# A change to a kernel

A Trainium2 kernel in Tile. Each change is traced through the code before it is run; then its result is given, and at the end why.

## The inputs

From the reference program:

~~~python
D_MODEL = 1024
BATCH = 1
SEQ = 512
DEPTH = 2
CHUNK = 64
EPS = 1e-6
NEG_INF = -1e30
Q_BLOCK = 128
N_MIXERS = 4
GROUP_W = D_MODEL // N_MIXERS
D_MIX = N_MIXERS * GROUP_W
HEAD_DIM = 64
POOL_WINDOWS = (2, 4, 8, 16)
N_POOL_GROUPS = len(POOL_WINDOWS)
POOL_GROUP = GROUP_W // N_POOL_GROUPS
CA_HEADS = GROUP_W // HEAD_DIM
CA_LEFT_CHUNKS = 8
CA_MAX_REL = 256
CA_REL_SIZE = CHUNK + CA_MAX_REL
SA_HEADS = GROUP_W // HEAD_DIM
IDX_HEADS = 8
IDX_DIM = 64
TOPK_MAX = 256
MLA_HEADS = 4
MLA_NOPE = 64
MLA_ROPE = 32
MLA_V = GROUP_W // MLA_HEADS
Q_LORA = 256
KV_LORA = 128
ROPE_BASE = 10000.0
T5_BUCKETS = 32
T5_MAX_DIST = 128
D_FF = -(-8 * D_MODEL // (3 * 256)) * 256
IN_NAMES = tuple(n for n, _ in IN_SPLITS)
IN_OFFSETS = tuple(int(o) for o in np.cumsum([w for _, w in IN_SPLITS])[:-1])
IN_WIDTH = sum(w for _, w in IN_SPLITS)
GRID_W = 64
CTX_LEN = 256
N_MIXERS_2 = 2
N_HEADS = 16
N_KV_HEADS = 4
HEAD_DIM_2 = D_MODEL // N_HEADS
Q_DIM = N_HEADS * HEAD_DIM_2
def setup_inputs(seed=0):
    out = dict(first_inputs(seed))
    for name, value in second_inputs(seed + 1).items():
        if name != "x":
            out[name + "_2"] = value
    return out
def setup_inputs(seed=0):
    import zlib
    import numpy as np
    out = dict(_drawn_inputs(seed))
    spreads = {}
    factors = {'mla_g_cq': 5.983,
     'mla_g_ckv': 3.073,
     'ctx_2': 3.291,
     'norm_mix_2': 7.325,
     'norm_ffn_2': 3.524,
     'attn_q_norm_2': 8.0,
     'attn_k_norm_2': 8.0,
     'moe_b_rg_2': 7.864,
     'moe_b_re_2': 6.267,
     'final_norm_2': 2.816}
    for name, (base, spread) in spreads.items():
        noise = np.random.default_rng([zlib.crc32(name.encode()), seed]).standard_normal(out[name].shape)
        drawn = base * np.exp(spread * noise) if base else spread * noise
        out[name] = jnp.asarray(drawn.astype(out[name].dtype))
    for name, factor in factors.items():
        out[name] = (out[name] * factor).astype(out[name].dtype)
    return out
~~~

## The kernel

This version passes the check below. Parts that the changes do not touch are left out, as marked.

~~~python
import math
from contextlib import ExitStack
import numpy as np
import concourse.bass as bass
import concourse.tile as tile
from concourse import mybir
from concourse.bass import ds
from concourse._compat import with_exitstack
from concourse.masks import make_identity
F32 = mybir.dt.float32
F32R = mybir.dt.float32r
BF16 = mybir.dt.bfloat16
I32 = mybir.dt.int32
AF = mybir.ActivationFunctionType
OP = mybir.AluOpType
AX = mybir.AxisListType
PSUM = bass.MemoryType.PSUM
P = 128
S = 512
D = 1024
KB = D // P
DFF = 2816
EPS = 1e-6
NEG = -1e30
BIG = 1e30
GONE = -3e38
# ... lines 27 to 76 left out
def t5_buckets():
    rel = 127 - np.arange(640)
    n = np.abs(rel)
    nf = np.maximum(n, 1).astype(np.float32)
    large = 8 + (np.log(nf / np.float32(8)) / np.float32(math.log(16.0)) * np.float32(8)).astype(np.int32)
    large = np.minimum(large, 15)
    return np.where(rel > 0, 16, 0) + np.where(n < 8, n, large)
PARAMS = (("g_mix", 16), ("g_ffn", 16), ("g_final", 8), ("norm_mix_2", 16),
          ("norm_ffn_2", 16), ("final_norm_2", 8), ("g_group", 16), ("b_mod", 96), ("b_mod_2", 96), ("pool_scale", 4),
          ("mla_g_cq", 4), ("mla_g_ckv", 2), ("qk_norm", 4))
COL = {n: sum(r for _, r in PARAMS[:i]) for i, (n, _) in enumerate(PARAMS)}
N_COLS = sum(r for _, r in PARAMS)
OUT_SHAPE = (D, S)
@with_exitstack
def trunk_kernel(ctx: ExitStack, tc: tile.TileContext, A, out, parts=("a0", "a1", "b0", "b1"), ffn=True, probe=None):
    nc = tc.nc
    V, SC, G, T, SP = nc.vector, nc.scalar, nc.gpsimd, nc.tensor, nc.sync
    const = ctx.enter_context(tc.tile_pool(name="const", bufs=1))
    small = ctx.enter_context(tc.tile_pool(name="small", bufs=3))
    ident = const.tile([P, P], F32, name="ident")
    make_identity(nc, ident)
    ones = const.tile([P, P], F32, name="ones")
    V.memset(ones, 1.0)
    rstd2 = const.tile([P, 8], F32, name="rstd2")
    carry = ctx.enter_context(ExitStack())
    ctx_raw = carry.enter_context(tc.tile_pool(name="carry", bufs=1, side="right")).tile([P, 4, 256], F32, name="ctx_raw")
    X = [const.tile([P, S], F32, name=f"x{k}") for k in range(KB)]
    pc = const.tile([P, N_COLS], F32, name="pc")
    SC.dma_start(pc, A["p_cols"])
    def col(name, j, n=1):
        return pc[:, COL[name] + j:COL[name] + j + n]
    def rsqrt(v, n, tag="rs_y"):
        y = small.tile([P, 16], F32, name=tag)[:, :n]
        t = small.tile([P, 16], F32, name="rs_t")[:, :n]
        g = small.tile([P, 16], F32, name="rs_h")[:, :n]
        V.tensor_scalar(t.bitcast(I32), v.bitcast(I32), 1, None, op0=OP.arith_shift_right)
        V.tensor_scalar(y.bitcast(I32), t.bitcast(I32), -1, 0x5F3759DF, op0=OP.mult, op1=OP.add)
        V.tensor_tensor(out=g, in0=y, in1=v, op=OP.mult)
# ... lines 115 to 119 left out
        return y
    class Chain:
        def __init__(self):
            self.prev = None
        def __call__(self, out_, **kw):
            i = T.matmul(out_, **kw)
            if self.prev is not None:
                behind_(i, self.prev, "sums that share a bank")
            self.prev = i
    def token_rstd(bank, sqs, inv, nt=4, tag="rs_y"):
        b = bank()
        mm = Chain()
        v = small.tile([P, 16], F32, name="rs_v")[:, :nt]
        for c, ts in enumerate((sqs[:-1], sqs[-1:])):
            for i in range(nt):
                for j, sq in enumerate(ts):
                    mm(b[:, 4 * c + i:4 * c + i + 1], lhsT=sq[:, i * P:(i + 1) * P], rhs=ones[:, 0:1],
                       start=j == 0, stop=j == len(ts) - 1)
            s_ = b[:, 4 * c:4 * c + nt]
            if c == 0:
                V.tensor_scalar(v, s_, inv, EPS, op0=OP.mult, op1=OP.add)
            else:
                V.scalar_tensor_tensor(out=v, in0=s_, scalar=inv, in1=v, op0=OP.mult, op1=OP.add)
        token_rstd.last = mm.prev
        return rsqrt(v, nt, tag)
    def bcast_cols(bank, r, nt=4):
        b = bank()
        for i in range(nt):
            T.matmul(b[:, i * P:(i + 1) * P], lhsT=r[:, i:i + 1].to_broadcast([P, P]), rhs=ident,
                     start=True, stop=True)
        return b
    def split(hi, lo, src):
        SC.copy(hi, src)
        V.tensor_tensor(out=lo, in0=src, in1=hi.bitcast(F32), op=OP.subtract)
    def gemm(out_, whi, wlo, rh, rl, kb, cols=None, rcols=slice(None)):
        n, last = 0, 3 * kb - 1
        for k in range(kb):
            a = whi[:, k] if cols is None else whi[:, k, cols]
            b = wlo[:, k] if cols is None else wlo[:, k, cols]
            for (l, r) in ((a, rh[k]), (a, rl[k]), (b, rh[k])):
                T.matmul(out_, lhsT=l, rhs=r[:, rcols], start=n == 0, stop=n == last)
                n += 1
    acc = None
    def squares(tp, xs, n=S, gain=None):
        own = 2 if acc is None else 1
        sqs = []
        for k in range(KB):
            sq = tp.tile([P, S], F32, name="sq", tag="t")[:, :n] if k >= own or acc is None else acc()[:, :n]
            SC.activation(sq, xs[k][:, :n], AF.Square, scale=1.0 if gain is None else gain[:, k:k + 1])
            if k >= own and k < KB - 1:
                a = sqs[k % own]
                (V if gain is not None or (k % 2 if own == 2 else k >= KB - 3) else G).tensor_tensor(out=a, in0=a, in1=sq, op=OP.add)
            else:
                sqs.append(sq)
            yield sqs
    def norm_rstd(bank, tp, xs, n=S):
        for sqs in squares(tp, xs, n):
            pass
        return token_rstd(bank, sqs, 1.0 / D, n // P)
    def modulate(bank, tp, hp, xs, gain, shift, n=S, rstd=None):
        nt = n // P
        rb = bcast_cols(bank, norm_rstd(bank, tp, xs, n) if rstd is None else rstd, nt)
        hi = [hp.tile([P, S], F32R, name="h", tag="h")[:, :n] for _ in range(KB)]
        lo = [hp.tile([P, S], F32R, name="h", tag="h")[:, :n] for _ in range(KB)]
        for k in range(KB):
            t = tp.tile([P, S], F32, name="ht", tag="t")[:, :n]
# ... lines 186 to 197 left out
    def mod_tile(key):
        mods[key] = const.tile([P, 48], F32, name="mod" + key)
    def behind_(i, prev, why):
        tc.add_manual_dep(i.ins, prev.ins.name,
                          mybir.DependencyInfo(mybir.DependencyClass.NoSync, mybir.DependencyReason.DATA), reason=why)
    def mod_blocks(mp, key, blocks, per=1, after=None):
# ... lines 204 to 206 left out
        if cond not in crow:
            crow.clear()
            crow[cond] = crp.tile([P, D], F32, name="crow", tag="crow")
# ... lines 210 to 214 left out
        for j in blocks:
            if (j - j0) % per == 0:
                t = mp.tile([P, per, D], F32, name="mw", tag="mw")
# ... lines 218 to 223 left out
        V.tensor_tensor(out=mods[key][:, j0:j + 1], in0=mods[key][:, j0:j + 1], in1=col(bias, 48 * l + j0, j + 1 - j0),
                        op=OP.add)
    def gain_col(key, ch, name, j):
        g = const.tile([P, 8], F32, name=f"gc_{key}{ch}")
        V.scalar_tensor_tensor(out=g, in0=mods[key][:, ch * 8:ch * 8 + 8], scalar=1.0, in1=col(name, j, 8),
                               op0=OP.add, op1=OP.mult)
        return g
    def first_block():
        nonlocal crp
        es = ExitStack()
        with es:
            pool = lambda name, bufs, **kw: es.enter_context(tc.tile_pool(name=name, bufs=bufs, **kw))
# ... lines 236 to 241 left out
            acc = lambda: tp.tile([P, S], F32, name="p", tag="p", bufs=3)
            def banks(tag, bufs):
                return lambda: ps.tile([P, S], F32, name="ps_" + tag, tag=tag, bufs=bufs)
            gbank, sbank, tbank, obank, mbank = (
                banks("g", 2), banks("s", 3), banks("t", 1), banks("o", 1), banks("m", 1))
            tmp = lambda: tp.tile([P, S], F32, name="t", tag="t")
            keep = lambda name, dt=F32: p1.tile([P, S], dt, name=name, tag=name)
            mod_tile("a0"); mod_tile("a1"); mod_tile("b0"); mod_tile("b1"); mod_tile("bc")
            with tc.tile_pool(name="init", bufs=8) as init:
# ... lines 251 to 259 left out
            zt = lambda dt=F32: zp.tile([P, S], dt, name="z", tag="z")
            rope = p1.tile([P, S], F32, name="rope")
            SP.dma_start(rope[64:128], A["k_rope1"])
            swap = p1.tile([P, 32], F32, name="swap")
            SP.dma_start(swap[64:96], A["k_swap"][0:32, 0:32])
            ict = p1.tile([P, 2, 16], F32, name="ict")
            SP.dma_start(ict, A["k_ic"].rearrange("b p t -> p b t"))
            iwt = p1.tile([P, 2], F32, name="iwt")
            SP.dma_start(iwt, A["k_iw"])
            wpl = p1.tile([P, 2, P], F32, name="wpool")
            V.memset(wpl, 0.0)
            def toeplitz(src, name):
                b = p1.tile([P, 4, S], F32, name=name, tag="toep")
                SP.dma_start(b, bass.AP(tensor=src.tensor, offset=src.offset, ap=[[1, P], [640, 4], [1, S]]))
                G.memset(b[0:64, :, 0:64], NEG)
                return b
            def wsplit(src, n=P, kb=KB):
                wh = wp.tile([P, KB, P], F32R, name="wh", tag="wh")
                wlo = wp.tile([P, KB, P], F32R, name="wl", tag="wl")
                split(wh[:, :kb, :n], wlo[:, :kb, :n], src)
                return wh, wlo
            ctx_t = []
            def ctx_norm():
                xs = []
                for k in range(KB):
# ... lines 285 to 288 left out
                    ctx_t.append(zp.tile([P, S], F32R, name="y", tag="y", bufs=4) if k < 4 else keep(f"sq{k - 4}", F32R))
# ... lines 290 to 298 left out
            def ctx_kv():
                wq = A["attn_w_qkv_2"][0].rearrange("(k p) n -> p k n", p=P)
                for c in range(2):
                    r = ring.tile([P, KB, 256], F32, name="raw", tag="raw")
                    SP.dma_start(r, wq[:, :, 1024 + 256 * c:1280 + 256 * c])
                    for j in range(2):
                        wh, wlo = wsplit(r[:, :, j * P:(j + 1) * P])
                        b = gbank()
                        gemm(b[:, :256], wh, wlo, [t[:, 256:] for t in ctx_t], [t[:, :256] for t in ctx_t], KB)
                        SC.copy(ctx_raw[:, 2 * c + j], b[:, :256])
            def layer(l):
# ... lines 310 to 317 left out
                LOW, HIGH = slice(0, 64), slice(64, 128)
                def zchunk(c0, n):
                    r = ring.tile([P, KB, 256], F32, name="raw", tag="raw")
                    SP.dma_start(r[:, :, :n], wl[:, :, c0:c0 + n])
                    return r
                def zblock(raw, c, n=P, rc=slice(None), w=S):
                    wh, wlo = wsplit(raw[:, :, c:c + n], n)
                    b = gbank()
                    gemm(b[:n, :w], wh, wlo, hi, lo, KB, cols=slice(0, n), rcols=rc)
                    return b
                def stack_q(b, rows, scale, w=S, t=None, h=LOW):
                    if t is None:
                        t = zt(F32R)
                    o = HIGH if h == LOW else LOW
                    if scale == 1.0:
                        SC.copy(t[h, :w], b[rows, :w])
                        V.tensor_tensor(out=t[o, :w], in0=b[rows, :w], in1=t[h, :w].bitcast(F32), op=OP.subtract)
                    else:
                        SC.mul(t[h, :w], b[rows, :w], scale)
                        V.scalar_tensor_tensor(out=t[o, :w], in0=b[rows, :w], scalar=scale,
                                               in1=t[h, :w].bitcast(F32), op0=OP.mult, op1=OP.subtract)
                    return t
                def stack_k(b, rows, kh, kl, h=LOW):
                    SC.copy(kh[0:64], b[rows])
                    SC.copy(kh[64:128], b[rows])
                    V.tensor_tensor(out=kl[h], in0=b[rows], in1=kh[h].bitcast(F32), op=OP.subtract)
                def scores(b, w, qs, q0, kh, kl, h=LOW):
                    T.matmul(b[:, :w], lhsT=qs[:, q0:q0 + P], rhs=kh[:, :w], start=True, stop=False)
                    T.matmul(b[:, :w], lhsT=qs[h, q0:q0 + P], rhs=kl[h, :w], start=False, stop=True)
                r = ring.tile([P, KB, 256], F32, name="raw", tag="raw")
# ... lines 348 to 367 left out
                iw = small.tile([P, 3, 8], F32, name="iw", bufs=2)
# ... lines 369 to 385 left out
                sv = p1.tile([P, 256], F32, name="sv")
                SC.copy(sv, b[:, :256])
                isc = {}
                for i in (1, 2, 3):
                    w = P * (i + 1)
                    acc = p1.tile([P, w], F32, name=f"iacc{i}")
                    for h in range(8):
                        b = sbank()
                        scores(b, w, iq[h], (i - 1) * P, ikh, ikl)
                        rl = tp.tile([P, S], F32, name="rl", tag="rl", bufs=2)
# ... lines 396 to 406 left out
                def attend(score, vf, bias, scale):
                    y, todo, behind = [], [], []
                    def turn():
                        p, w, pts = todo.pop()
                        pb = tbank()
                        for j in range(w // P):
                            T.transpose(pb[:, j * P:(j + 1) * P], p[:, j * P:(j + 1) * P], ident)
                        pt = tp.tile([P, S], F32, name="pt", tag="pt", bufs=4)
                        SC.copy(pt[:, :w], pb[:, :w])
                        pts.append(pt)
                    def values():
# ... lines 418 to 422 left out
                        if i == 3:
# ... lines 424 to 428 left out
                            t = zp.tile([P, S], F32, name="y", tag="y", bufs=4)
# ... lines 430 to 432 left out
                    for pr in range(2):
                        o, mm = None, Chain()
                        rs = small.tile([P, 8], F32, name="rs")
                        for i in range(4):
                            w = P * (i + 1)
                            pts = []
                            for h in (2 * pr, 2 * pr + 1):
                                rm = small.tile([P, 1], F32, name="rm")
                                b = sbank()
                                score(b, w, h, i)
                                p = tp.tile([P, S], F32, name="p", tag="p", bufs=3)
# ... lines 444 to 465 left out
                def group_rstd(y):
                    sqs = []
                    for t in y:
                        sq = tmp()
                        SC.activation(sq, t, AF.Square)
                        sqs.append(sq)
                    return token_rstd(mbank, sqs, 1.0 / 256, tag="gn_y")
                def group_norm(m, y, rstd):
                    rb = bcast_cols(mbank, rstd)
                    for j in range(2):
                        f = 2 * m + j
                        V.scalar_tensor_tensor(out=y[j], in0=y[j], scalar=col("g_group", 8 * l + f), in1=rb,
                                               op0=OP.mult, op1=OP.mult)
                        mixh[f] = hp.tile([P, S], F32R, name="h", tag="h")
                        mixl[f] = hp.tile([P, S], F32R, name="h", tag="h")
                        split(mixh[f], mixl[f], y[j])
                def feat2(c0):
                    r = zchunk(c0, 256)
                    outl = []
                    for j in range(2):
                        b = zblock(r, 128 * j)
                        t = zt()
                        SC.copy(t, b)
                        outl.append(t)
                    return outl
                cvf = feat2(768)
                cv = []
                for i2 in range(2):
# ... lines 494 to 500 left out
                    cv.append(t)
                def vat(ts):
                    return lambda h, j: ts[j // 2][:, (j % 2) * 256 + h * 64:(j % 2) * 256 + h * 64 + 64]
                cq_, ckh, ckl = [], [], []
# ... lines 505 to 528 left out
                v = small.tile([P, 16], F32, name="rs_v")[:, :8]
# ... lines 530 to 546 left out
                for bi in range(2):
                    s = u[bi]
                    steps = (1, 2) if bi == 0 else (1, 2, 4, 8)
                    ptmp = lambda: tp.tile([P, S], F32, name="pm", tag="rl", bufs=2)
# ... lines 551 to 560 left out
                    e = small.tile([P, 16], F32, name="pe")
# ... lines 562 to 573 left out
                r = ring.tile([P, 2, D], F32, name="raw", tag="raw").rearrange("p a b -> p (a b)")
# ... lines 575 to 614 left out
                for bi in range(2):
                    b = mbank()
                    T.matmul(b, lhsT=wpl[:, bi], rhs=yd[bi], start=True, stop=True)
                    y = zp.tile([P, S], F32, name="y", tag="y", bufs=4)
# ... lines 619 to 621 left out
                def mla_scores(b, w, h, i):
                    (qh, ql), (kh, kl) = mq[h], mk[h]
                    n = 0
                    for (q_, k_) in ((qh, kh), (ql, kh), (qh, kl)):
                        T.matmul(b[:, :w], lhsT=q_[0:96, i * P:(i + 1) * P], rhs=k_[0:96, :w], start=n == 0, stop=n == 2)
                        n += 1
                y3 = attend(mla_scores, vat(mv), None, float(96 ** -0.5))
                for i in (1, 2, 3):
                    w = P * (i + 1)
                    work = isc[i][:, :w]
                    for _ in range(16):
                        m8 = small.tile([P, 8], F32, name="m8", bufs=2)
# ... lines 634 to 640 left out
                def w_out(ks):
                    nk = len(ks)
                    for c in range(4):
                        r = ring.tile([P, KB, 256], F32, name="raw", tag="raw")
# ... lines 645 to 658 left out
                def sbias(h, i):
                    w = P * (i + 1)
                    if i == 0:
                        return t5[:, h, w - 1::-1]
                    t = tp.tile([P, S], F32, name="sb", tag="rl", bufs=2)
                    G.tensor_tensor(out=t[:, :w], in0=t5[:, h, w - 1::-1], in1=isc[i][:, :w], op=OP.add)
                    return t[:, :w]
# ... lines 666 to 694 left out
                def mod_row():
                    for _ in range(min(2, len(rows))):
                        k_, j_ = rows.pop(0)
                        mod_blocks(mp, k_, range(j_, j_ + 4), after=step)
                for g0 in range(0, 22, 4):
                    nb = min(4, 22 - g0)
                    gh, gl, w2r = [], [], []
                    for c in range(0, nb, 2):
                        r1 = ring.tile([P, KB, 256], F32, name="raw", tag="raw")
                        SP.dma_start(r1, w1[:, :, (g0 + c) * P:(g0 + c + 2) * P])
                        r3 = ring.tile([P, KB, 256], F32, name="raw", tag="raw")
# ... lines 706 to 720 left out
                    for c in range(0, nb, 2):
                        r2 = ring.tile([P, 2, D], F32, name="raw", tag="raw")
                        SP.dma_start(r2, w2[:, g0 + c:g0 + c + 2])
                        w2r.append(r2)
                    for n2 in range(4):
                        wh = wp.tile([P, 4, 256], F32R, name="wh", tag="wh")
                        wlo = wp.tile([P, 4, 256], F32R, name="wl", tag="wl")
# ... lines 728 to 749 left out
            if "a1" in parts:
# ... lines 751 to 760 left out
                v = small.tile([P, 16], F32, name="rs_v")[:, :8]
# ... lines 762 to 770 left out
    acc = None
    def end_first(k, rb):
        SC.activation(X[k], X[k], AF.Copy, scale=col("g_final", k))
        G.tensor_tensor(out=X[k], in0=X[k], in1=rb, op=OP.mult)
    def store():
        for k in range(KB):
            SP.dma_start(out[k * P:(k + 1) * P], X[k])
    es2 = ctx.enter_context(ExitStack())
    if "b0" not in parts:
        carry.close()
    if not ({"b0", "b1"} & set(parts)):
        if "a1" in parts:
            with tc.tile_pool(name="psn", bufs=1, space=PSUM) as ps:
                rb = bcast_cols(lambda: ps.tile([P, S], F32, name="psb", tag="b"), rstd2[:, 0:4])
                xr = const.tile([P, S], F32, name="xr")
                SC.copy(xr, rb)
                for k in range(KB):
                    end_first(k, xr)
        store()
        return
    tp2 = es2.enter_context(tc.tile_pool(name="tp2", bufs=4))
    tmp2 = lambda: tp2.tile([P, S], F32, name="t", tag="t")
    rc = es2.enter_context(tc.tile_pool(name="rc", bufs=1))
    row = rc.tile([P, 352], F32, name="row")
    iota64, rank4 = row[:, 0:64], row[:, 64:68]
    iota32, codes, steps = row[:, 68:100], row[:, 100:324], row[:, 324:331]
    tri = rc.tile([P, P], BF16, name="tri")
    ones16 = rc.tile([P, P], BF16, name="ones16")
    routers = {}
    def prepare(bank):
        SC.dma_start(row, A["k_row"].to_broadcast([P, 352]))
        V.memset(ones16, 1.0)
        t = tmp2()
        SC.dma_start(t[:, 0:P], A["k_tri"])
        SC.dma_start(t[:, P:2 * P + 8], A["k_turn"])
        SC.copy(tri, t[:, 0:P])
        for l in range(2):
            key = f"b{l}"
            wr = rc.tile([P, KB, 36], F32, name=f"wr{l}")
            SC.dma_start(wr[:, :, 0:4], A["moe_w_rg_2"][l].rearrange("(k p) n -> p k n", p=P))
            SC.dma_start(wr[:, :, 4:36], A["moe_w_re_2"][l].rearrange("(k p) n -> p k n", p=P))
            bias = rc.tile([P, 36], F32, name=f"bias{l}")
            SC.dma_start(bias[:, 0:4], A["moe_b_rg_2"][l:l + 1].to_broadcast([P, 4]))
            SC.dma_start(bias[:, 4:36], A["moe_b_re_2"][l:l + 1].to_broadcast([P, 32]))
            gain, shift = gain_col(key, 4, "norm_ffn_2", 8 * l), mods[key][:, 24:32]
            b = bank()
            mm = Chain()
            for k in range(KB):
                mm(b[:, 0:36], lhsT=shift[:, k:k + 1].to_broadcast([P, P]), rhs=wr[:, k], start=k == 0, stop=k == KB - 1)
            u = tmp2()
            for j, v in enumerate((gain, shift)):
                c = slice(j * P, (j + 1) * P)
                V.tensor_tensor(out=u[:, c].rearrange("p (k q) -> p k q", k=KB), in0=v[:, :, None].to_broadcast([P, KB, 16]),
                                in1=t[:, P:2 * P].rearrange("p (k q) -> p k q", k=KB), op=OP.mult)
                mm(b[:, 36 + 8 * j:44 + 8 * j], lhsT=u[:, c], rhs=t[:, 2 * P:2 * P + 8], start=True, stop=True)
            V.tensor_tensor(out=bias, in0=bias, in1=b[:, 0:36], op=OP.add)
            V.tensor_tensor(out=wr, in0=wr, in1=gain[:, :, None].to_broadcast([P, KB, 36]), op=OP.mult)
            turned = rc.tile([P, 2, KB], F32, name=f"turned{l}")
            V.tensor_copy(turned, b[:, 36:52].rearrange("p (j k) -> p j k", j=2))
            routers[l] = (wr, bias, turned)
    def attention():
        es = ExitStack()
        with es:
            pool = lambda name, bufs, **kw: es.enter_context(tc.tile_pool(name=name, bufs=bufs, **kw))
            ring2 = pool("ring2", 3)
            def raw2(src, a, b):
                r = ring2.tile([P, a, b], F32, name="raw", tag="raw")
                SP.dma_start(r, src)
                return r
            ps = pool("psa", 1, space=PSUM)
            ac = pool("ac", 1)
            qp = pool("qp", 16)
            pre = ExitStack()
            wp = pre.enter_context(tc.tile_pool(name="wp2", bufs=2))
            apre = pre.enter_context(tc.tile_pool(name="apre", bufs=1))
            hp2 = pre.enter_context(tc.tile_pool(name="hp2", bufs=16))
            def banks(tag, bufs):
                return lambda: ps.tile([P, S], F32, name="ps_" + tag, tag=tag, bufs=bufs)
            gbank, tbank, obank = banks("g", 1), banks("t", 2), banks("o", 1)
            sbank = lambda: ps.tile([P, D], F32, name="ps_s", tag="s", bufs=2)
            def wsplit(src):
                wh = wp.tile([P, KB, P], F32R, name="wh", tag="wh")
                wlo = wp.tile([P, KB, P], F32R, name="wl", tag="wl")
                split(wh, wlo, src)
                return wh, wlo
            KD = [ac.tile([P, 768], F32R, name=f"kd{j}") for j in range(4)]
            KL = [ac.tile([P, 768], F32R, name=f"kl{j}") for j in range(2)]
            VT = ac.tile([P, 6, 256], F32, name="vt")
            rq = ac.tile([P, 4, 16], F32, name="rq")
            swap = apre.tile([P, P], F32, name="swap2")
            SC.dma_start(swap, A["k_swap"])
            blk = ac.tile([P, 2], F32, name="blk")
            SC.dma_start(blk, A["k_blk"])
            cs = apre.tile([P, 2, S], F32, name="cs")
# ... lines 865 to 867 left out
            def wchunk(c0):
                return raw2(wq[:, :, c0:c0 + 256], KB, 256)
            def head_rstd(sq, nt):
                b = gbank()
                for i in range(nt):
                    T.matmul(b[:, 2 * i:2 * i + 2], lhsT=sq[:, i * P:(i + 1) * P], rhs=blk, start=True, stop=True)
                v = small.tile([P, 16], F32, name="rs_v")[:, :2 * nt]
                V.tensor_scalar(v, b[:, :2 * nt], 1.0 / 64, EPS, op0=OP.mult, op1=OP.add)
                return rsqrt(v, 2 * nt)
            def head_bcast(r, nt):
                b = sbank()[:, :S]
                for i in range(nt):
                    for hh in range(2):
                        T.matmul(b[64 * hh:64 * hh + 64, i * P:(i + 1) * P],
                                 lhsT=r[:, 2 * i + hh:2 * i + hh + 1].to_broadcast([P, 64]), rhs=ident,
                                 start=True, stop=True)
                return b
            def roped(b, nm):
                f = tmp2()
                SC.copy(f, b)
                sq = tmp2()
                SC.activation(sq, f, AF.Square)
                b2 = obank()
                T.matmul(b2, lhsT=swap, rhs=f, start=True, stop=True)
                t = tmp2()
                V.scalar_tensor_tensor(out=t, in0=b2, scalar=gs[:, nm:nm + 1], in1=cs[:, 1], op0=OP.mult, op1=OP.mult)
                V.scalar_tensor_tensor(out=f, in0=f, scalar=gq[:, nm:nm + 1], in1=cs[:, 0], op0=OP.mult, op1=OP.mult)
                V.tensor_tensor(out=f, in0=f, in1=t, op=OP.add)
                return f, sq
            def stack_k(f, j, cols):
                for hh in range(2):
                    sl = slice(64 * hh, 64 * hh + 64)
                    kd, kl = KD[2 * j + hh][:, cols], KL[j][sl, cols]
                    SC.copy(kd[0:64], f[sl])
                    SC.copy(kd[64:128], f[sl])
                    V.tensor_tensor(out=kl, in0=f[sl], in1=kd[sl].bitcast(F32), op=OP.subtract)
            raws = {}
            def wblock(n):
                c0 = (1024 + 128 * n) if n < 4 else 128 * (n - 4)
                if n % 2 == 0:
                    raws[n // 2] = wchunk(c0)
                return wsplit(raws[n // 2][:, :, (n % 2) * P:(n % 2 + 1) * P])
            ahead = [wblock(0), wblock(1)]
            def latents(n):
                wh, wlo = ahead.pop(0)
                b = tbank()
                gemm(b, wh, wlo, hi, lo, KB)
                if n + 2 < 12:
                    ahead.append(wblock(n + 2))
                return b
# ... lines 918 to 952 left out
            for j in range(8):
                b = latents(4 + j)
                f, sq = roped(b, 0)
                for hh in range(2):
                    t = qp.tile([P, S], F32R, name="q", tag="q")
# ... lines 958 to 966 left out
                if "a1" in parts and j == 1:
                    xr = apre.tile([P, S], F32, name="xr")
# ... lines 969 to 976 left out
            oh = oo.tile([P, 8, S], F32R, name="oh")
            ol = oo.tile([P, 8, S], F32R, name="ol")
            core = ExitStack()
            pp = core.enter_context(tc.tile_pool(name="pp", bufs=3))
            ptp = core.enter_context(tc.tile_pool(name="ptp", bufs=8))
# ... lines 982 to 1006 left out
            def stage2(p, g, pt2):
                for jh in range(2):
                    pb = tbank()
                    for j in range(3):
                        T.transpose(pb[:, j * P:(j + 1) * P], p[:, (3 * jh + j) * P:(3 * jh + j + 1) * P], ident)
                    (V.tensor_copy if jh else SC.copy)(
                        pt2[jh][:, :, g], pb[:, :3 * P].rearrange("p (j q) -> p j q", j=3))
            before, todo = iter(()), []
            for kp in range(2):
                for i in range(4):
                    pts = []
                    rs = small.tile([P, 8], F32, name="rs")
                    for kk in range(2):
                        kv = 2 * kp + kk
                        hr = slice(64 * kk, 64 * kk + 64)
                        pts += [ptp.tile([P, 3, 4, P], F32, name="pt", tag="pt") for _ in range(2)]
                        for g in range(4):
                            h = 4 * kv + g
                            rm = small.tile([P, 1], F32, name="rm")
# ... lines 1026 to 1032 left out
                            p = pp.tile([P, 768], F32, name="p", tag="p")
# ... lines 1034 to 1042 left out
            for _ in before:
                pass
            core.close()
            wp = pool("wp3", 2)
            wo = A["attn_w_o_2"][0].rearrange("(a b g d) n -> a b d g n", a=2, b=2, g=4)
            for c in range(4):
                r = ring2.tile([P, KB, 256], F32, name="raw", tag="raw")
# ... lines 1050 to 1052 left out
                for j in range(2):
                    n = 2 * c + j
                    wh, wlo = wsplit(r[:, :, j * P:(j + 1) * P])
                    b = tbank()
# ... lines 1057 to 1059 left out
    def project(bank, raw2, wsplit, w, rh, rl, g):
        wv = w.rearrange("(k p) n -> p k n", p=P)
        for c in range(2):
            r = raw2(wv[:, :, c * S:(c + 1) * S], KB, S)
            for j in range(4):
                n = 4 * c + j
                wh, wlo = wsplit(r[:, :, j * P:(j + 1) * P])
                b = bank()
                gemm(b, wh, wlo, rh, rl, KB)
                V.scalar_tensor_tensor(out=X[n], in0=b, scalar=g[:, n:n + 1], in1=X[n], op0=OP.mult, op1=OP.add)
    def fourier():
        es = ExitStack()
        with es:
            pool = lambda name, bufs, **kw: es.enter_context(tc.tile_pool(name=name, bufs=bufs, **kw))
            ring2 = pool("ring2", 4)
            hp2 = pool("hp2", 24)
            ht = lambda dt=F32R: hp2.tile([P, S], dt, name="h", tag="h")
            def raw2(src, a, b):
                r = ring2.tile([P, a, b], F32, name="raw", tag="raw")
                SP.dma_start(r, src)
                return r
            fc = pool("fc", 1)
            wp = pool("wp3", 4)
            ps = pool("psf", 8, space=PSUM)
            bank = lambda: ps.tile([P, S], F32, name="psb", tag="b")
            w4 = lambda dt=F32R: wp.tile([P, D], dt, name="w4", tag="w4")
            def wsplit(src):
                wh, wlo = [w4().rearrange("p (k n) -> p k n", k=KB) for _ in range(2)]
                split(wh, wlo, src)
                return wh, wlo
            rd = fc.tile([P, 2, S], F32, name="rd")
            SP.dma_start(rd, A["k_dftd"].rearrange("(k p) n -> p k n", p=P))
            rn = fc.tile([P, 2, 514], F32, name="rn")
            SP.dma_start(rn, A["k_dftn"].rearrange("(k p) n -> p k n", p=P))
            dh = fc.tile([P, 2, S], F32R, name="dh")
            dl = fc.tile([P, 2, S], F32R, name="dl")
            split(dh, dl, rd)
            nh = fc.tile([P, 2, 514], F32R, name="nh")
            nl = fc.tile([P, 2, 514], F32R, name="nl")
# ... lines 1099 to 1101 left out
            h0 = fc.tile([P, KB], F32, name="h0")
            hi, lo = [], []
            for k in range(KB):
# ... lines 1105 to 1107 left out
                eo = hp2.tile([P, S], F32, name="eo", tag="eo", bufs=3)
# ... lines 1109 to 1120 left out
            y0 = fc.tile([P, 8], F32, name="y0")
# ... lines 1122 to 1160 left out
    def moe(l):
        key = f"b{l}"
        es = ExitStack()
        with es:
            pool = lambda name, bufs, **kw: es.enter_context(tc.tile_pool(name=name, bufs=bufs, **kw))
            ring2 = pool("ring2", 11)
            mc = pool("mc", 1)
            ps = pool("psm", 1, space=PSUM)
            def banks(tag, bufs):
                return lambda: ps.tile([P, S], F32, name="ps_" + tag, tag=tag, bufs=bufs)
            bank, ebank, sbank = banks("a", 2), banks("e", 4), banks("s", 2)
            router = ExitStack()
            rp = router.enter_context(tc.tile_pool(name="rp", bufs=1))
            wr, bias, turned = routers[l]
            r = norm_rstd(bank, tp2, X)
            th = [mc.tile([P, KB, P], F32R, name=f"th{i}") for i in range(4)]
            tl = [mc.tile([P, KB, P], F32R, name=f"tl{i}") for i in range(4)]
            def turn(hf, i):
                b = (sbank if hf and i < 2 else ebank)()
                for j in range(4):
                    T.transpose(b[:, j * P:(j + 1) * P], X[4 * hf + j][:, i * P:(i + 1) * P], ident)
                bv = b.rearrange("p (m k) -> p k m", k=KB)
                dst = (slice(None), slice(None), slice(64 * hf, 64 * hf + 64))
                if i % 2:
                    t = tmp2()
                    tv = t.rearrange("p (m k) -> p k m", k=KB)
                    SC.activation(t, b, AF.Copy, scale=r[:, i:i + 1])
                    SC.copy(th[i][dst], tv)
                    G.tensor_tensor(out=tl[i][dst], in0=tv, in1=th[i][dst].bitcast(F32), op=OP.subtract)
                else:
                    SC.activation(th[i][dst], bv, AF.Copy, scale=r[:, i:i + 1])
                    V.scalar_tensor_tensor(out=tl[i][dst], in0=bv, scalar=r[:, i:i + 1], in1=th[i][dst].bitcast(F32),
                                           op0=OP.mult, op1=OP.subtract)
            b = bank()
            mm = Chain()
            mm.prev = token_rstd.last
            for i in range(4):
                for k in range(KB):
                    mm(b[:, 36 * i:36 * i + 36], lhsT=X[k][:, i * P:(i + 1) * P], rhs=wr[:, k], start=k == 0, stop=k == KB - 1)
            L = rp.tile([P, 4, 36], F32, name="L")
            V.tensor_tensor(out=L, in0=b[:, :144].rearrange("p (i n) -> p i n", i=4),
                            in1=r[:, :, None].to_broadcast([P, 4, 36]), op=OP.mult)
            V.tensor_tensor(out=L, in0=L, in1=bias[:, None, :].to_broadcast([P, 4, 36]), op=OP.add)
            for hf in range(2):
                for i in range(4):
                    turn(hf, i)
            lg, le = L[:, :, 0:4], L[:, :, 4:36]
            def t3(n, name):
                return (mc if name in ("pl", "gt") else rp).tile([P, 4, n], F32, name=name)
            def first_max(src, order, n, name):
                mx = t3(1, name + "x")
                V.tensor_reduce(out=mx, in_=src, axis=AX.X, op=OP.max)
                eq = t3(n, name + "e")
                V.tensor_tensor(out=eq, in0=src, in1=mx.to_broadcast([P, 4, n]), op=OP.is_equal)
                V.tensor_tensor(out=eq, in0=eq, in1=order[:, None, :].to_broadcast([P, 4, n]), op=OP.mult)
                t = t3(1, name + "t")
                V.tensor_reduce(out=t, in_=eq, axis=AX.X, op=OP.max)
                V.tensor_tensor(out=eq, in0=eq, in1=t.to_broadcast([P, 4, n]), op=OP.is_equal)
                return mx, eq
# ... lines 1220 to 1238 left out
            M = rp.tile([P, 4, 32], BF16, name="M")
# ... lines 1240 to 1252 left out
            gh = mc.tile([P, 4, 32, 2], F32R, name="gh")
# ... lines 1254 to 1266 left out
            over = mc.tile([P, 7, 32], F32, name="over")
            cnt = mc.tile([P, 32], F32, name="cnt")
# ... lines 1269 to 1271 left out
            nov = mc.tile([P, 1], F32, name="nov")
            V.tensor_reduce(out=nov, in_=over, axis=AX.XY, op=OP.add)
            novi = mc.tile([P, 1], I32, name="novi")
# ... lines 1275 to 1279 left out
            ht = lambda tag, bufs, dt=F32R: xp.tile([P, S], dt, name=tag, tag=tag, bufs=bufs)
            w1, w3, w2 = A["moe_w1_2"][l], A["moe_w3_2"][l], A["moe_w2_2"][l]
            g2 = mods[key][:, 40:48]
            def load_all(ws, a):
                n = 2048 // ws[0].shape[-1]
                parts_ = [[] for _ in ws]
                for k0 in range(0, a, n):
                    for j, w in enumerate(ws):
                        t = ring2.tile([P, n, w.shape[-1]], F32, name="raw", tag="raw")
                        SP.dma_start(t, w.rearrange("(p k) n -> p k n", k=a)[:, k0:k0 + n])
                        parts_[j].append(t)
                return [lambda k, v=v: v[k // n][:, k % n] for v in parts_]
            def affine(out_, in_, k0, n):
                for j, k in enumerate((k0, k0 + 1)):
                    c = slice(j * n, (j + 1) * n)
                    g_, s_ = turned[:, 0, k:k + 1], turned[:, 1, k:k + 1]
                    if j:
                        V.tensor_scalar(out_[:, c], in_[:, c], g_, s_, op0=OP.mult, op1=OP.add)
                    else:
                        SC.activation(out_[:, c], in_[:, c], AF.Identity, bias=s_, scale=g_)
# ... lines 1300 to 1403 left out
            def scatter(ys, sts, n):
                for k in range(KB):
                    b = sbank()
                    m, last = 0, 2 * len(ys) - 1
                    for y, st in zip(ys, sts):
                        for part in y[k // 4]:
                            T.matmul(b, lhsT=part[:n, (k % 4) * P:(k % 4 + 1) * P], rhs=st[:n], start=m == 0, stop=m == last)
                            m += 1
                    V.scalar_tensor_tensor(out=X[k], in0=b, scalar=g2[:, k:k + 1], in1=X[k], op0=OP.mult, op1=OP.add)
            def spread(o, n):
                b = bank()
                for i in range(4):
                    T.transpose(b[:n, i * P:(i + 1) * P], o[i].bitcast(F32), ident)
                st = ht("st", 3)
                SC.copy(st[:n], b[:n])
                return st
            def choose(q4):
                e0 = 4 * q4
                O = [ht("o", 2).rearrange("p (i s) -> p i s", i=2) for _ in range(2)]
# ... lines 1423 to 1431 left out
                for pr in range(2):
# ... lines 1433 to 1438 left out
                    gate = small.tile([P, 1], F32, name="gate", bufs=4)
# ... lines 1440 to 1450 left out
                    def mid():
                        nonlocal nxt
                        if done:
                            scatter(*done.pop(), P)
                        if pr and q4 < 7:
                            nxt = choose(q4 + 1)
# ... lines 1457 to 1461 left out
            with tc.For_i(0, nreg, 1):
                m = small.tile([P, 1], F32, name="om")
# ... lines 1464 to 1467 left out
                eo = small.tile([P, 32], F32, name="eo")
                V.tensor_reduce(out=eo, in_=oh.rearrange("p (r e) -> p e r", r=7), axis=AX.X, op=OP.add)
                ei = small.tile([P, 32], F32, name="ei")
                V.tensor_tensor(out=ei, in0=eo, in1=iota32, op=OP.mult)
                ex = small.tile([P, 1], F32, name="ex")
                V.tensor_reduce(out=ex, in_=ei, axis=AX.X, op=OP.add)
                exi = small.tile([P, 1], I32, name="exi")
                V.tensor_copy(exi, ex)
                base = small.tile([P, 1], F32, name="base")
# ... lines 1477 to 1480 left out
                pc_ = small.tile([P, 4], F32, name="pc")
# ... lines 1482 to 1484 left out
                gc_ = small.tile([P, 4], F32, name="gc")
                V.tensor_reduce(out=gc_, in_=pe, axis=AX.X, op=OP.add)
                gr = small.tile([P, 4, 2], F32R, name="gr")
# ... lines 1488 to 1497 left out
                gate = small.tile([P, 1], F32, name="gate", bufs=4)
# ... lines 1499 to 1504 left out
    with tc.block(schedule_with_timeline_sim=True):
# ... lines 1506 to 1511 left out
        if "b1" in parts:
            if not routers:
                with tc.tile_pool(name="psr", bufs=2, space=PSUM) as ps:
                    prepare(lambda: ps.tile([P, S], F32, name="psb", tag="b"))
            fourier()
            moe(1)
            with tc.tile_pool(name="psn", bufs=4, space=PSUM) as ps:
                bank = lambda: ps.tile([P, S], F32, name="psb", tag="b")
                rb = bcast_cols(bank, norm_rstd(bank, tp2, X))
                for k in range(KB):
                    V.scalar_tensor_tensor(out=X[k], in0=X[k], scalar=col("final_norm_2", k), in1=rb,
                                           op0=OP.mult, op1=OP.mult)
    store()
_INS = ['w_in', 'pool_w', 'w_out', 'ffn_w1', 'ffn_w3', 'ffn_w2', 'attn_w_qkv_2', 'attn_w_o_2',
        'fourier_w_o_2', 'moe_w_rg_2', 'moe_b_rg_2', 'moe_w_re_2', 'moe_b_re_2', 'moe_w1_2', 'moe_w3_2', 'moe_w2_2']
def lay_out(inputs):
# ... lines 1528 to 1533 left out
    qk = np.stack([np.tile(v["attn_q_norm_2"][0], 2), np.tile(v["attn_k_norm_2"][0], 2)])
# ... lines 1535 to 1546 left out
def kernel(**inputs):
    import concourse.bacc as _bacc
    from concourse.bass_utils import run_bass_kernel_spmd as _run
    arrays = lay_out(inputs)
    nc = _bacc.Bacc("TRN2", target_bir_lowering=False, num_devices=1)
    aps = {k: nc.dram_tensor(f"in_{k}", v.shape, mybir.dt.from_np(v.dtype), kind="ExternalInput").ap()
           for k, v in arrays.items()}
    out = nc.dram_tensor("out_0", OUT_SHAPE, F32, kind="ExternalOutput").ap()
    with tile.TileContext(nc) as tc:
        trunk_kernel(tc, aps, out)
    r = _run(nc, [{f"in_{k}": v for k, v in arrays.items()}], core_ids=[0])
    return np.ascontiguousarray(r.results[0]["out_0"].T)[None]
~~~

## The check

Each version is built for the chip and then run in the instruction-level simulator with its race detector on. The run must end, and the outputs must be finite and agree with the reference within bounds. A version can fail by a data race, a semaphore race, a deadlock, NaN or inf, wrong values, a read of memory that it has not written, or a refusal by the build. The simulator fills memory that was never written with NaN and refuses most reads of bytes that still belong to an earlier tile. Tile gives a tile its slot at its first write; tiles of one tag take their slots in the order in which the code first writes them, while other ready work may be reordered; a deadlock over slots is found when the kernel is built.

## Change 1, to the kernel above

~~~diff
--- before.py
+++ after.py
@@ -1,3 +1,4 @@
+import itertools
 import math
 from contextlib import ExitStack
 import numpy as np
@@ -130,7 +131,7 @@
         b = bank()
         mm = Chain()
         v = small.tile([P, 16], F32, name="rs_v")[:, :nt]
-        for c, ts in enumerate((sqs[:-1], sqs[-1:])):
+        for c, ts in enumerate((sqs[:-1], sqs[-1:]) if len(sqs) == 3 else (sqs,)):
             for i in range(nt):
                 for j, sq in enumerate(ts):
                     mm(b[:, 4 * c + i:4 * c + i + 1], lhsT=sq[:, i * P:(i + 1) * P], rhs=ones[:, 0:1],
@@ -166,9 +167,9 @@
         for k in range(KB):
             sq = tp.tile([P, S], F32, name="sq", tag="t")[:, :n] if k >= own or acc is None else acc()[:, :n]
             SC.activation(sq, xs[k][:, :n], AF.Square, scale=1.0 if gain is None else gain[:, k:k + 1])
-            if k >= own and k < KB - 1:
+            if k >= own and not (own == 2 and k == KB - 1):
                 a = sqs[k % own]
-                (V if gain is not None or (k % 2 if own == 2 else k >= KB - 3) else G).tensor_tensor(out=a, in0=a, in1=sq, op=OP.add)
+                (V if gain is not None or (k % 2 if own == 2 else k >= KB - 2) else G).tensor_tensor(out=a, in0=a, in1=sq, op=OP.add)
             else:
                 sqs.append(sq)
             yield sqs
@@ -790,6 +791,11 @@
         return
     tp2 = es2.enter_context(tc.tile_pool(name="tp2", bufs=4))
     tmp2 = lambda: tp2.tile([P, S], F32, name="t", tag="t")
+    banks8 = {}
+    def open_banks():
+        ps = es2.enter_context(tc.tile_pool(name="ps8", bufs=1, space=PSUM))
+        for tag, bufs in (("a", 2), ("e", 4), ("s", 2)):
+            banks8[tag] = lambda tag=tag, bufs=bufs: ps.tile([P, S], F32, name="ps_" + tag, tag=tag, bufs=bufs)
     rc = es2.enter_context(tc.tile_pool(name="rc", bufs=1))
     row = rc.tile([P, 352], F32, name="row")
     iota64, rank4 = row[:, 0:64], row[:, 64:68]
@@ -837,7 +843,8 @@
                 r = ring2.tile([P, a, b], F32, name="raw", tag="raw")
                 SP.dma_start(r, src)
                 return r
-            ps = pool("psa", 1, space=PSUM)
+            psx = ExitStack()
+            ps = psx.enter_context(tc.tile_pool(name="psa", bufs=1, space=PSUM))
             ac = pool("ac", 1)
             qp = pool("qp", 16)
             pre = ExitStack()
@@ -1043,6 +1050,9 @@
             for _ in before:
                 pass
             core.close()
+            psx.close()
+            open_banks()
+            bank = banks8["a"]
             wp = pool("wp3", 2)
             wo = A["attn_w_o_2"][0].rearrange("(a b g d) n -> a b d g n", a=2, b=2, g=4)
             for c in range(4):
@@ -1053,7 +1063,7 @@
                 for j in range(2):
                     n = 2 * c + j
                     wh, wlo = wsplit(r[:, :, j * P:(j + 1) * P])
-                    b = tbank()
+                    b = bank()
                     gemm(b, wh, wlo, [oh[:, k] for k in range(KB)], [ol[:, k] for k in range(KB)], KB)
                     V.scalar_tensor_tensor(out=X[n], in0=b, scalar=mods["b0"][:, 16 + n:17 + n], in1=X[n],
                                            op0=OP.mult, op1=OP.add)
@@ -1080,8 +1090,8 @@
                 return r
             fc = pool("fc", 1)
             wp = pool("wp3", 4)
-            ps = pool("psf", 8, space=PSUM)
-            bank = lambda: ps.tile([P, S], F32, name="psb", tag="b")
+            turns = itertools.cycle("eaeseaes")
+            bank = lambda: banks8[next(turns)]()
             w4 = lambda dt=F32R: wp.tile([P, D], dt, name="w4", tag="w4")
             def wsplit(src):
                 wh, wlo = [w4().rearrange("p (k n) -> p k n", k=KB) for _ in range(2)]
@@ -1165,10 +1175,7 @@
             pool = lambda name, bufs, **kw: es.enter_context(tc.tile_pool(name=name, bufs=bufs, **kw))
             ring2 = pool("ring2", 11)
             mc = pool("mc", 1)
-            ps = pool("psm", 1, space=PSUM)
-            def banks(tag, bufs):
-                return lambda: ps.tile([P, S], F32, name="ps_" + tag, tag=tag, bufs=bufs)
-            bank, ebank, sbank = banks("a", 2), banks("e", 4), banks("s", 2)
+            bank, ebank, sbank = (banks8[t] for t in "aes")
             router = ExitStack()
             rp = router.enter_context(tc.tile_pool(name="rp", bufs=1))
             wr, bias, turned = routers[l]
@@ -1192,14 +1199,21 @@
                     V.scalar_tensor_tensor(out=tl[i][dst], in0=bv, scalar=r[:, i:i + 1], in1=th[i][dst].bitcast(F32),
                                            op0=OP.mult, op1=OP.subtract)
             b = bank()
-            mm = Chain()
-            mm.prev = token_rstd.last
+            for k in range(KB):
+                c = 64 * (k % 2)
+                i = T.matmul(b[c:c + 36], lhsT=wr[:, k], rhs=X[k], start=k < 2, stop=k >= KB - 2)
+                if k == 0:
+                    behind_(i, token_rstd.last, "the norm first")
+            lt = tmp2()
+            SC.copy(lt[:100], b[:100])
+            b = bank()
             for i in range(4):
-                for k in range(KB):
-                    mm(b[:, 36 * i:36 * i + 36], lhsT=X[k][:, i * P:(i + 1) * P], rhs=wr[:, k], start=k == 0, stop=k == KB - 1)
+                last = T.transpose(b[:, 100 * i:100 * i + 100], lt[:100, i * P:(i + 1) * P], ident[:100, :100])
+            bv = b[:, :400].rearrange("p (i n) -> p i n", i=4)
             L = rp.tile([P, 4, 36], F32, name="L")
-            V.tensor_tensor(out=L, in0=b[:, :144].rearrange("p (i n) -> p i n", i=4),
-                            in1=r[:, :, None].to_broadcast([P, 4, 36]), op=OP.mult)
+            V.tensor_copy(L, bv[:, :, 0:36])
+            V.tensor_tensor(out=L, in0=bv[:, :, 64:100], in1=L, op=OP.add)
+            V.tensor_tensor(out=L, in0=L, in1=r[:, :, None].to_broadcast([P, 4, 36]), op=OP.mult)
             V.tensor_tensor(out=L, in0=L, in1=bias[:, None, :].to_broadcast([P, 4, 36]), op=OP.add)
             for hf in range(2):
                 for i in range(4):
@@ -1511,16 +1525,14 @@
                 moe(0)
         if "b1" in parts:
             if not routers:
-                with tc.tile_pool(name="psr", bufs=2, space=PSUM) as ps:
-                    prepare(lambda: ps.tile([P, S], F32, name="psb", tag="b"))
+                open_banks()
+                prepare(banks8["a"])
             fourier()
             moe(1)
-            with tc.tile_pool(name="psn", bufs=4, space=PSUM) as ps:
-                bank = lambda: ps.tile([P, S], F32, name="psb", tag="b")
-                rb = bcast_cols(bank, norm_rstd(bank, tp2, X))
-                for k in range(KB):
-                    V.scalar_tensor_tensor(out=X[k], in0=X[k], scalar=col("final_norm_2", k), in1=rb,
-                                           op0=OP.mult, op1=OP.mult)
+            rb = bcast_cols(banks8["a"], norm_rstd(banks8["a"], tp2, X))
+            for k in range(KB):
+                V.scalar_tensor_tensor(out=X[k], in0=X[k], scalar=col("final_norm_2", k), in1=rb,
+                                       op0=OP.mult, op1=OP.mult)
     store()
 _INS = ['w_in', 'pool_w', 'w_out', 'ffn_w1', 'ffn_w3', 'ffn_w2', 'attn_w_qkv_2', 'attn_w_o_2',
         'fourier_w_o_2', 'moe_w_rg_2', 'moe_b_rg_2', 'moe_w_re_2', 'moe_b_re_2', 'moe_w1_2', 'moe_w3_2', 'moe_w2_2']
~~~

### Trace

1. The hunks, in order.
- `import itertools`: no buffer.
- `token_rstd`: two passes only when `len(sqs) == 3`, otherwise one pass over `sqs` in PSUM columns 0..nt-1.
- `squares`: with `own == 1` the last square is also added into `sqs[0]`; the V/G split moves to `k >= KB - 2`.
- `open_banks`: new PSUM pool `ps8` on `es2`, tags a (2), e (4), s (2), tiles [128, 512] fp32.
- `attention`: `psa` moves to its own stack `psx`.
- `attention` end: `psx.close()`, `open_banks()`, `bank = banks8["a"]`.
- Output projection takes `bank()` in place of `tbank()`.
- `fourier`: pool `psf` (8 slots, one tag) replaced by the cycle "eaeseaes" over `ps8`.
- `moe`: pool `psm` replaced by `banks8`.
- `moe` router: new matmuls into `b[c:c + 36]`, copy `lt[:100] <- b[:100]`, four transposes, sum of columns 0:36 and 64:100 into `L`.
- Tail: `psr` and `psn` replaced by `banks8["a"]`.

2. `squares` and `token_rstd`. In the second block `acc = None` stands before `end_first`, so `own = 2`. Trips k=0,1 append; k=2..6 add into `sqs[k % 2]`; k=7 meets `own == 2 and k == KB - 1` and appends. The length is 3 and the two passes remain, columns 0..3 and 4..7. With `own = 1`: k=0 appends, k=1..7 add into `sqs[0]`, k=1..5 on G and k=6,7 on V when `gain` is None. The length is 1, there is one pass with `start` and `stop` both true, and `v = s_*inv + EPS` covers all eight squares. In `group_rstd` the length is 2: one pass, per i the trip j=0 has `start`, j=1 has `stop`. Do the groups sharing a bank disturb each other? `Chain` orders them, so column i is complete before the `start` of column i+1, and a `start` clears bits, not data. The sums stay right. First-block callers near line 751 are left out.

3. PSUM space. `psa` holds g 1 bank, t 2, o 1, and s 2 × [128, 1024] fp32 = 2 × 4 KiB = 4 banks: 8 in all. `ps8` holds 2 + 4 + 2 = 8. They cannot coexist, and `psx.close()` comes before `open_banks()`. After the close the projection uses `bank`, not `tbank`. `psa` is now closed while `ac` and `qp`, opened later, are still live; those are SBUF pools, and `psa` is the only PSUM pool open in the printed lines. The call to `prepare` on the default path is left out.

4. Projection. n = 0..7 alternate over the two slots of tag a. Each tile is written by 24 matmuls and read once by `scalar_tensor_tensor` into `X[n]`, so tile n+2 needs only that read of tile n. No cycle of slots arises.

5. `fourier`. Calls 0..7 give e, a, e, s, e, a, e, s: four e, two a, two s, exactly the slot counts. Call 8 (e) needs the slot of call 0, call 9 (a) that of call 1, call 11 (s) that of call 3: the same distance of 8 as the old single tag. Any 8 consecutive tiles can be live together. The body is left out.

6. Router banks in `moe`. `norm_rstd` takes tile 1 of tag a, the logits take tile 2, the transposes take tile 3. Tile 3 needs a free slot of tag a, and tile 1 gives one: it is released after the two VectorE reads into `v`; these depend on nothing later. No deadlock follows.

7. The new matmuls by hand. `lhsT=wr[:, k]` is [128, 36] and `rhs=X[k]` is [128, 512], so the output is 36 partitions × 512 fp32, one bank.
- k=0: c=0, partitions 0..35, start.
- k=1: c=64, partitions 64..99, start.
- k=4: c=0, accumulate.
- k=6: c=0, stop. k=7: c=64, stop.
Do the two open groups clash? The Trainium skill, "PSUM — Partial Sum Buffer", states that a first matmul clears bits only in the quadrants it writes and that groups in different quadrants of a bank are independent. The even group touches quadrants 0 and 1, the odd group 2 and 3. The start partitions 0 and 64 are legal column positions, and all eight share the same rows of the array. Accumulation is sound.

8. The read after them: `SC.copy(lt[:100], b[:100])`. It reads partitions 0..99, columns 0..511 of tile 2. The writers under this tile covered 0..35 and 64..99. Who writes partitions 36..63? No line between `b = bank()` and the copy does; there is no memset. The same page states that in a written quadrant the partitions beyond the output keep their data and only the bit is set, so the even group leaves 36..63 untouched. That is 28 partitions × 2 KiB read without a write.

9. Whose bytes are they? Tag a has two slots, and in `moe(0)` both have been used: the eight projection tiles of step 4 wrote all 128 partitions × 512 columns of each. Partitions 36..63 of tile 2 therefore still belong to an earlier tile, a projection output or the norm tile. The simulator refuses such a read. Tile orders the copy after the matmuls, so no race comes first, and the gap exists on every schedule. The fault is met in `moe(0)`.

10. Downstream, briefly. The transposes take `lt[:100, i*128:(i+1)*128]` with `ident[:100, :100]` and write [128, 100] at columns 0, 100, 200, 300, ending at 400 ≤ 512; byte offsets 400·i are 4-byte aligned. They do not accumulate, so sharing the bank is harmless. `L` takes columns 0:36 and 64:100 of each block, even plus odd k, then `r` and `bias`: the same logits as before. `tensor_tensor` has one PSUM input, which is legal. Columns 36:64 are dropped, but the refused read comes before that.

11. Removed order. The old `Chain` edges between router matmuls go; only k=0 keeps an edge behind `token_rstd.last`. Each group accumulates into one region that Tile tracks, and the groups are independent by step 7. At the tail, `norm_rstd` and `bcast_cols` take two tiles of tag a, which fits two slots.

12. Weighing. The printed lines show no illegal operand and no excess of banks; the changed lifetime of `psa` and `ps8` is the remaining build risk and depends on builder behaviour and omitted lines. The read of partitions 36..63 in `SC.copy(lt[:100], b[:100])` is certain on every schedule and hits bytes of an earlier tile, so it ranks above NaN or wrong values. The forecast is a refused read of memory this tile never wrote.

Verdict before the run: it reads memory that it has not written, or goes out of bounds (chance of passing: 6 in 100).

### Result

The version read memory that it had not written, or went out of bounds.

~~~text
RuntimeError: Attempt to read data for psum tensor ps_a_14152 (id: 849) accessed memory that's potentially conflicting with
  - ps_a_14053 (line 798, id: 847)
~~~

## Trying a fix

Steps 8 and 9 found it: `ps_a_14152` (id 849) is the logits tile, and `SC.copy(lt[:100], b[:100])` reads its unwritten partitions 36..63, which still belong to `ps_a_14053` (id 847), likely a projection tile. The repair skips them and keeps `lt[:100]` finite.

~~~diff
--- before.py
+++ after.py
@@ -1206,5 +1206,7 @@
                     behind_(i, token_rstd.last, "the norm first")
             lt = tmp2()
-            SC.copy(lt[:100], b[:100])
+            V.memset(lt[32:64], 0.0)
+            for c in (0, 64):
+                SC.copy(lt[c:c + 36], b[c:c + 36])
             b = bank()
             for i in range(4):
~~~

The copies now read only the matmul outputs, 0..35 and 64..99, and the memset fills 32..63 first, so `lt[:100]` is wholly written and rows 36..63 add zeros in the transposes. Starts 0, 32 and 64 are quadrant starts, and no tile is added. What remains is what the first fault hid: the interleaved groups of one bank, the changed sum order of near-tied logits, and the later use of `ps8` by `fourier`, `moe(1)` and the tail. Chance of passing: 85 in 100.

The patched version passed the check.

The run confirms that the two copies and the zeroed rows remove the refused read, and that the interleaved groups, the new sum order and the later uses of `ps8` pass together; none was tested alone, and the patched version was not run on a chip. The patch cures the fault: no row of the gap is read from PSUM. It gives up the single copy for a memset and two copies, and leaves the rest of the change in place.

## Why change 1 failed

A tile's slot keeps an earlier tile's bytes until the new tile writes them, so a copy may cover only partitions written under its own tile. This is the check's own rule, as the message reports. Before the change the router read only `b[:, :144]`, fully written by four [128, 36] groups.

The Trainium skill, "PSUM — Partial Sum Buffer", says that unwritten bytes keep their old data and stay readable, so a chip raises no error here. The stale rows land in columns 36:64 of each transposed block, which `L` skips. Whether a non-finite stale value would spread through the transpose was not run.

The trace in hindsight. Step 8 decided it and holds, and step 9 tied the gap to an earlier tile of tag a. The failing run settles part of the build risk left open in step 12: the version built with the changed lifetimes of `psa` and `ps8`. The patched version then passed, which bears out the outcome that steps 7, 10 and 11 expect for the matmuls, the transposes and the removed edges. Step 10 calls the logits the same as before, but they match only up to rounding, because the even and odd k are now summed apart and then added. Steps 2, 3 and 5 rested partly on left-out lines. The placing of the fault in `moe(0)` and the older tile's identity in step 9 are likely, not confirmed by the message.

To carry over. When matmuls write separate partition ranges of one PSUM tile and a single copy evacuates a span covering them, list the partitions written under that tile and compare them with the partitions read. Discarding the gap later does not make the read acceptable to the simulator.
